# A change to a kernel

A Trainium2 kernel in raw Bass for eight cores. Each change is traced through the code before it is run; then its result is given, and at the end why.

## The inputs

From the reference program:

~~~python
D_MODEL = 1024
BATCH = 8
SEQ = 2048
DEPTH = 4
N_MIXERS = 2
CONV_WIDTH = 3
ML_HEADS = 4
ML_V_DIM = D_MODEL // ML_HEADS
ML_QK_DIM = ML_V_DIM // 2
ML_QK_W = ML_HEADS * ML_QK_DIM
ML_V_W = ML_HEADS * ML_V_DIM
ML_IN_W = 2 * ML_QK_W + 2 * ML_V_W + 2 * ML_HEADS
ML_CHUNK = 64
GATE_SOFTCAP = 15.0
D_FF = ((8 * D_MODEL // 3 + 127) // 128) * 128
EPS = 1e-6
kernel_name = "hybrid_shortconv_mlstm_convffn_adaln"
def setup_inputs(seed: int = 0) -> dict:
    key = jax.random.key(seed)
    ks = jax.random.split(key, 24)
    n_sc = (DEPTH + 1) // 2
    n_ml = DEPTH // 2
    d = D_MODEL
    f32 = jnp.float32
    nrm = lambda k, shape, s: jax.random.normal(k, shape, f32) * s
    return {
        "x": nrm(ks[0], (BATCH, SEQ, d), 1.0),
        "c": nrm(ks[1], (BATCH, d), 1.0),
        "ada_w": nrm(ks[2], (DEPTH, d, 6 * d), 0.2 * d ** -0.5),
        "ada_b": nrm(ks[3], (DEPTH, 6 * d), 0.02),
        "norm_mix_g": 1.0 + nrm(ks[4], (DEPTH, d), 0.05),
        "norm_ffn_g": 1.0 + nrm(ks[5], (DEPTH, d), 0.05),
        "sc_w_in": nrm(ks[6], (n_sc, d, 3 * d), d ** -0.5),
        "sc_conv_w": nrm(ks[7], (n_sc, CONV_WIDTH, d), CONV_WIDTH ** -0.5),
        "sc_w_out": nrm(ks[8], (n_sc, d, d), d ** -0.5),
        "ml_w_in": nrm(ks[9], (n_ml, d, ML_IN_W), d ** -0.5),
        "ml_b_i": nrm(ks[10], (n_ml, ML_HEADS), 0.1),
        "ml_b_f": jnp.linspace(3.0, 6.0, ML_HEADS, dtype=f32)[None, :] + nrm(ks[11], (n_ml, ML_HEADS), 0.1),
        "ml_norm_g": 1.0 + nrm(ks[12], (n_ml, ML_V_W), 0.05),
        "ml_w_out": nrm(ks[13], (n_ml, ML_V_W, d), ML_V_W ** -0.5),
        "ffn_w_up": nrm(ks[14], (DEPTH, d, 2 * D_FF), d ** -0.5),
        "ffn_conv_w": nrm(ks[15], (DEPTH, CONV_WIDTH, 2 * D_FF), CONV_WIDTH ** -0.5),
        "ffn_conv_b": nrm(ks[16], (DEPTH, 2 * D_FF), 0.02),
        "ffn_w_down": nrm(ks[17], (DEPTH, D_FF, d), D_FF ** -0.5),
        "final_norm_g": 1.0 + nrm(ks[18], (d,), 0.05),
    }
~~~

## The kernel

This version passes the check below. Parts that the changes do not touch are left out, as marked.

~~~python
import numpy as np
from contextlib import ExitStack
import concourse.bass as bass
import concourse.mybir as mybir
from concourse.bass_utils import run_bass_kernel_spmd
F32 = mybir.dt.float32
BF16 = mybir.dt.bfloat16
AF = mybir.ActivationFunctionType
ALU = mybir.AluOpType
DT_SIZE = {F32: 4, BF16: 2}
D = 1024
T = 2048
DEPTH = 4
DFF = 2816
NUP = 2 * DFF // 128
NCH = 8
HALF = 1024
TT = 512
# ... lines 19 to 23 left out
W_BYTES = 71680
ML_IN = 3080
PL = 320
P_ADAB, P_NMG, P_NFG, P_MIX, P_FCW, P_FCB = 0, 48, 56, 64, 136, 268
P_C = DEPTH * PL
P_FNG = P_C + 8
NP_COLS = P_FNG + 8
# ... lines 31 to 36 left out
def ap_ranges(ap):
# ... lines 38 to 51 left out
    if n_outer > 256:
        hi = sum((c - 1) * abs(s) for s, c in free) + 1
# ... lines 54 to 64 left out
class Sched:
# ... lines 66 to 119 left out
    def op(self, eng, fn, reads=(), writes=(), mark=True, dma=None, extra_deps=()):
# ... lines 121 to 149 left out
        for k, v in deps.items():
# ... lines 151 to 159 left out
            waits.append((k, v))
        self.ops[eng].append((waits, fn, tok if (mark or dma is not None) else None))
        self.nops += 1
        return tok
    def wait_only(self, eng, toks):
        waits = []
        for k, v in toks:
            if self.seen[eng].get(k, 0) < v:
                self.seen[eng][k] = v
                waits.append((k, v))
        self.ops[eng].append((waits, None, None))
    def act(self, out, in_, func, **kw):
        reads = [in_] + [v for k, v in kw.items() if _isap(v) and k != "accum_out"]
        writes = [out] + ([kw["accum_out"]] if "accum_out" in kw else [])
        return self.op("act", lambda e: e.activation(out=out, in_=in_, func=func, **kw), reads, writes)
    def tt(self, out, in0, in1, op):
        return self.op("dve", lambda e: e.tensor_tensor(out=out, in0=in0, in1=in1, op=op), [in0, in1], [out])
    def tt_pool(self, out, in0, in1, op):
        return self.op("pool", lambda e: e.tensor_tensor(out=out, in0=in0, in1=in1, op=op), [in0, in1], [out])
    def copy_pool(self, out, in_):
        return self.op("pool", lambda e: e.tensor_copy(out=out, in_=in_), [in_], [out])
    def stt(self, out, in0, scalar, in1, op0, op1):
        reads = [in0, in1] + ([scalar] if _isap(scalar) else [])
        return self.op("dve", lambda e: e.scalar_tensor_tensor(out=out, in0=in0, scalar=scalar, in1=in1, op0=op0, op1=op1),
                       reads, [out])
    def ts(self, out, in0, s1, s2, op0, op1=None):
        reads = [in0] + [s for s in (s1, s2) if _isap(s)]
        if op1 is None:
            return self.op("dve", lambda e: e.tensor_scalar(out=out, in0=in0, scalar1=s1, scalar2=None, op0=op0), reads, [out])
        return self.op("dve", lambda e: e.tensor_scalar(out=out, in0=in0, scalar1=s1, scalar2=s2, op0=op0, op1=op1), reads, [out])
# ... lines 190 to 201 left out
    def mm(self, out, lhsT, rhs, start, stop, mark):
        return self.op("pe", lambda e: e.matmul(out, lhsT=lhsT, rhs=rhs, start=start, stop=stop),
                       [lhsT, rhs], [out], mark=mark)
    def group(self, out, lhs_list, rhs_list):
        n = len(lhs_list)
        for k in range(n):
            self.mm(out, lhs_list[k], rhs_list[k], k == 0, k == n - 1, k == n - 1)
    def transpose(self, out, in_, ident):
        return self.op("pe", lambda e: e.transpose(out, in_, ident), [in_, ident], [out])
    def dma(self, eng, out, in_, sem, writes=None, after=()):
        w = writes if writes is not None else ([] if _is_dram(out) else [out])
        r = [] if _is_dram(in_) else [in_]
        return self.op(eng, lambda e: e.dma_start(out=out, in_=in_), r, w, dma=sem, extra_deps=after)
# ... lines 215 to 235 left out
def build_program(layer_ids, final_norm=True):
    nl = len(layer_ids)
# ... lines 238 to 240 left out
    dr = {}
    dr["xT"] = nc.dram_tensor("xT", [D, T], F32, kind="ExternalInput").ap()
    dr["params"] = nc.dram_tensor("params", [128, NP_COLS], F32, kind="ExternalInput").ap()
    dr["consts"] = nc.dram_tensor("consts", [128, 512], F32, kind="ExternalInput").ap()
    dr["ada_w"] = nc.dram_tensor("ada_w", [nl, D, 6 * D], F32, kind="ExternalInput").ap()
    dr["ada_t"] = nc.dram_tensor("ada_t", [nl, 6 * D, D], F32, kind="ExternalInput").ap()
    dr["c_rows"] = nc.dram_tensor("c_rows", [128, D], F32, kind="ExternalInput").ap()
    dr["ffn_w_up"] = nc.dram_tensor("ffn_w_up", [nl, D, 2 * DFF], F32, kind="ExternalInput").ap()
    dr["ffn_w_down"] = nc.dram_tensor("ffn_w_down", [nl, DFF, D], F32, kind="ExternalInput").ap()
    if sc_layers:
        dr["sc_w_in"] = nc.dram_tensor("sc_w_in", [len(sc_layers), D, 3 * D], F32, kind="ExternalInput").ap()
        dr["sc_w_out"] = nc.dram_tensor("sc_w_out", [len(sc_layers), D, D], F32, kind="ExternalInput").ap()
    if ml_layers:
        dr["ml_w_in"] = nc.dram_tensor("ml_w_in", [len(ml_layers), D, ML_IN], F32, kind="ExternalInput").ap()
        dr["ml_w_out"] = nc.dram_tensor("ml_w_out", [len(ml_layers), D, D], F32, kind="ExternalInput").ap()
    yT = nc.dram_tensor("yT", [D, T], F32, kind="ExternalOutput").ap()
    with ExitStack() as es:
        S = Sched(nc, es)
        def sb(name, shape, dt):
            return es.enter_context(nc.sbuf_tensor(name, shape, dt))
        x_sb = sb("x_sb", [128, NCH, T], F32)
        h_sb = sb("h_sb", [128, 2, NCH, HALF], BF16)
        work = sb("work", [128, W_BYTES // 2], BF16)
        ring = sb("ring", [128, NS, NCH, 512], BF16)
        params = sb("params_sb", [128, NP_COLS], F32)
        consts = sb("consts_sb", [128, 256], F32)
        ident_bf = sb("ident_bf", [128, 128], BF16)
        ones_bf = sb("ones_bf", [128, 128], BF16)
# ... lines 269 to 275 left out
        ps = es.enter_context(nc.psum_tensor("ps", [128, 8, 512], F32))
# ... lines 277 to 279 left out
        def view(t, boff, shape, dt):
            n = 1
            for s in shape:
                n *= s
            nb = n * DT_SIZE[dt]
            a = t[:, boff // 2:(boff + nb) // 2]
            if dt != BF16:
                a = a.bitcast(dt)
            if len(shape) == 1:
                return a
            names = " ".join("d%d" % i for i in range(len(shape)))
            kw = {"d%d" % i: shape[i] for i in range(len(shape) - 1)}
            return a.rearrange("p (%s) -> p %s" % (names, names), **kw)
# ... lines 293 to 304 left out
        actv = cv_([22, HALF], BF16)
# ... lines 306 to 308 left out
        rs_v = cv_([2, 512], F32)
# ... lines 310 to 317 left out
        yb_sc = cv_([NCH, HALF], BF16)
        cv_ = Carver(0)
        yb_ml = cv_([8, 8, 128], BF16)
# ... lines 321 to 345 left out
        ld_sem = [S.dma_sem("ld%d" % i) for i in range(4 * NCH)]
# ... lines 347 to 351 left out
        crow_sem = S.dma_sem("crow")
        S.dma("sp", params[:, :], dr["params"], misc_sem)
        S.dma("sp", consts[:, 0:128], dr["consts"][:, 128:256], misc2_sem)
        S.dma("sp", consts[:, 128:256], dr["consts"][:, 384:512], cst_sem[0])
        S.dma("pool", ident_bf[:, :], dr["consts"][:, 0:128], cst_sem[1])
        S.dma("pool", ones_bf[:, :], dr["consts"][:, 384:512], cst_sem[2])
        xTv = dr["xT"].rearrange("(c p) t -> p c t", p=128)
        gates = ((), [(ring_sem[0], 16)], [(ring_sem[2], 32)], [(ring_sem[2], 32)])
        for n in range(4):
            for c in range(NCH):
                hs = slice(n * TT, (n + 1) * TT)
                S.dma("sp", x_sb[:, c, hs], xTv[:, c, hs], ld_sem[NCH * n + c], after=gates[n])
        for h in range(HEADS):
            S.copy(tri4[:, h, :], tri_f)
        S.act(condT[:, :], params[:, P_C:P_C + 8], AF.Silu)
        c_tmp = view(work, 45056, [D], F32)
        S.dma("sp", c_tmp, dr["c_rows"], crow_sem)
        blocks = []
        state = {"issued": 0, "consumed": 0}
        def issue_next():
            i = state["issued"]
            src, kc, ncols = blocks[i]
            s = i % NS
            if kc < 0:
                dst = ring[:, s, :, :].rearrange("p k n -> p (k n)").rearrange("p (m k) -> p m k", m=4)
                S.dma("pool", dst, src, ring_sem[s], writes=[ring[:, s, :, :]])
            elif isinstance(src, tuple):
                for n, part in enumerate(src):
                    cs = slice(n * ncols, (n + 1) * ncols)
                    S.dma("pool", ring[:, s, 0:kc, cs], part, (ring_sem, ring2_sem)[n][s], writes=[ring[:, s, :, cs]])
            else:
                S.dma("pool", ring[:, s, 0:kc, 0:ncols], src, ring_sem[s], writes=[ring[:, s, :, :]])
            state["issued"] += 1
        def wblock(w_ap, r0, nrows, c0, ncols):
            src = w_ap[r0:r0 + nrows, c0:c0 + ncols].rearrange("(kc p) n -> p kc n", p=128)
            blocks.append((src, nrows // 128, ncols))
            return len(blocks) - 1
        def wblock_rows(w_ap, r0):
            src = w_ap[r0:r0 + 512, :].rearrange("(m p) k -> p m k", p=128)
            blocks.append((src, -1, 1024))
            return len(blocks) - 1
        def wblock_two(w_ap, c0s, n):
            src = tuple(w_ap[0:D, c0:c0 + n].rearrange("(kc p) n -> p kc n", p=128) for c0 in c0s)
            blocks.append((src, D // 128, n))
            return len(blocks) - 1
        def use_block(bi, hold=0):
            assert bi == state["consumed"], (bi, state["consumed"])
            while state["issued"] < min(len(blocks), bi + NS - hold):
                issue_next()
            state["consumed"] += 1
            return ring[:, bi % NS, :, :]
        def done_block(bi):
            while state["issued"] < min(len(blocks), bi + 1 + NS):
                issue_next()
# ... lines 406 to 417 left out
        def next_bank():
            b = min(BANKS, key=lambda p: bank_use[p])
            touch(b)
            return ps[:, b, :]
        def pcol(col):
            return params[:, col:col + 1]
        def wchunks(slot, m, nk=NCH):
            return [slot[:, k, m * 128:(m + 1) * 128] for k in range(nk)]
        def hcols(hf, sl):
            return [h_sb[:, hf, k, sl] for k in range(NCH)]
        def ada_parts(li):
            l = layer_ids[li]
            slot_l = l % 2
            pb = l * PL
            psa = ps[:, 4, 448:496]
            def reg(j, on_dve=False):
                if on_dve:
                    return wblock_rows(dr["ada_t"][li], j * 512)
                return wblock(dr["ada_w"][li], 0, D, j * 512, 512)
            def consume(j, bi):
                slot = use_block(bi)
                for m in range(4):
                    q = 4 * j + m
                    S.group(psa[:, q:q + 1], wchunks(slot, m), [condT[:, k:k + 1] for k in range(NCH)])
                done_block(bi)
                finish(j, psa)
            def consume_dve(j, bi):
                slot = use_block(bi).rearrange("p k n -> p (k n)").rearrange("p (m k) -> p m k", m=4)
                def one(m):
                    q = 4 * j + m
                    S.stt_acc(slot[:, m, :], slot[:, m, :], cond_b, mods[:, slot_l, q:q + 1])
                    if m == 3:
                        done_block(bi)
                return [lambda m=m: one(m) for m in range(4)] + [lambda: finish(j, mods[:, slot_l, :])]
            def finish(j, src):
                lo, hi = 4 * j, 4 * j + 4
                S.tt(mods[:, slot_l, lo:hi], src[:, lo:hi], params[:, pb + P_ADAB + lo:pb + P_ADAB + hi], ALU.add)
                a8 = mods[:, slot_l, hi - 8:hi]
                if j in (3, 9):
                    pg = P_NMG if j == 3 else P_NFG
                    S.stt(a8, a8, 1.0, params[:, pb + pg:pb + pg + 8], ALU.add, ALU.mult)
                if j in (5, 11):
                    S.ts(a8, a8, 1.0, None, ALU.add)
            return reg, consume, consume_dve
        ada0 = ada_parts(0)
        def ada_head():
# ... lines 464 to 475 stand in the diff
            S.act(rsv, rsv, AF.Exp, scale=-0.5)
        def apply_step(hf, t2, c, gm_ap, sh_ap, on_pool=False):
            tok = slice(hf * HALF + t2 * TT, hf * HALF + (t2 + 1) * TT)
            tn = tmpn_v[:, c % 2, :]
            S.stt(tn, x_sb[:, c, tok], gm_ap[:, c:c + 1], rs_v[:, t2, :], ALU.mult, ALU.mult)
            dst = h_sb[:, hf, c, t2 * TT:(t2 + 1) * TT]
            if on_pool:
                S.ts_pool(dst, tn, sh_ap[:, c:c + 1], 1.0, ALU.add, ALU.mult)
            else:
                S.act(dst, tn, AF.Identity, bias=sh_ap[:, c:c + 1], scale=1.0)
        def norm_direct(hf, t2, dst):
            tok = slice(hf * HALF + t2 * TT, hf * HALF + (t2 + 1) * TT)
            for c in range(NCH):
                S.act(dst(c), x_sb[:, c, tok], AF.Square)
# ... lines 490 to 495 stand in the diff
            tok = slice(hf * HALF + t2 * TT, hf * HALF + (t2 + 1) * TT)
            xs = x_sb[:, c, tok]
            S.stt(xs, xs, params[:, P_FNG + c:P_FNG + c + 1], rs_v[:, t2, :], ALU.mult, ALU.mult)
        yTv = yT.rearrange("(c p) t -> p c t", p=128)
        stores = []
        def store(c, lo, hi):
            stores.append(S.dma("sp", yTv[:, c, lo:hi], x_sb[:, c, lo:hi], st_sem))
        def final_sum(t2):
            pn = next_bank()
            S.group(pn, [ones_bf[:, :]] * NCH, [h_sb[:, 1, c, t2 * TT:(t2 + 1) * TT] for c in range(NCH)])
            rstd_from(pn, rs_v[:, t2, :])
        class Side:
            def __init__(self, hf, gm_ap=None, sh_ap=None, dve_sum=False, pool_add=False):
                self.a, self.b = [], []
                self.dve_sum = dve_sum
                for t2 in range(2):
                    for c in range(NCH):
# ... lines 513 to 522 left out
            def square(self, hf, t2, c):
# ... lines 524 to 526 left out
                else:
                    S.act(tmpn_v[:, c % 2, :], x_sb[:, c, tok], AF.Square)
                    add = S.tt if self.dve_sum else S.tt_pool
# ... lines 530 to 536 left out
            def tick_b(self):
                if self.a:
                    self.a.pop(0)()
                elif self.b:
                    self.b.pop(0)()
            def rest(self):
                while self.a or self.b:
                    self.tick_b()
        def xupdate(pb_ap, mc, hf, t2, gate_ap):
            tok = slice(hf * HALF + t2 * TT, hf * HALF + (t2 + 1) * TT)
            xs = x_sb[:, mc, tok]
            S.stt(xs, pb_ap, gate_ap[:, mc:mc + 1], xs, ALU.mult, ALU.add)
        def conv3(dst, src, w_cols):
            w0, w1, w2 = w_cols
            n = HALF
            S.ts(dst, src[:, 2:2 + n], w2, None, ALU.mult)
            S.stt(dst, src[:, 1:1 + n], w1, dst, ALU.mult, ALU.add)
            S.stt(dst, src[:, 0:n], w0, dst, ALU.mult, ALU.add)
        def halo_in(dst2, halo_ap, hf):
            if hf == 0:
# ... lines 557 to 564 stand in the diff
                    for m in range(4):
                        mc = 4 * cg + m
                        pb_ap = next_bank()
                        S.group(pb_ap, wchunks(slots[cg], m), [rhs_fn(k, t2) for k in range(NCH)])
                        xupdate(pb_ap, mc, hf, t2, gate)
# ... lines 570 to 576 stand in the diff
            l = layer_ids[li]
            j = sc_layers.index(l)
            pb = l * PL
            w_in = dr["sc_w_in"][j]
            seq = []
            first = li == 0 and hf == 0
            naj = [0]
            def with_ada(entry):
                aj = None
                if li == 0:
                    aj = ({2: 4, 4: 5} if hf == 0 else {0: 6, 1: 7, 2: 8, 3: 9}).get(naj[0])
                naj[0] += 1
                seq.append(entry + (aj, None if aj is None else ada0[0](aj)))
            for i in range(2):
                for a in range(2):
                    f0 = 4 * i + 2 * a
# ... lines 593 to 598 stand in the diff
                    ngrp[0] += 1
                    if li == 0 and (ngrp[0] > 27 if first else ngrp[0] > 14):
                        side.tick_b()
                    elif li > 0 and (kind != "a" or ngrp[0] % 2 == 0):
                        side.tick_b()
                for kind, f0, bi, aj, abi in seq:
                    slot = use_block(bi)
                    if kind == "a" and first and f0 == 0:
                        halo_in(sc_pr[:, 0, 0:2], halo_pr[:, 0, :], hf)
                        halo_in(sc_pr[:, 1, 0:2], halo_pr[:, 1, :], hf)
# ... lines 609 to 617 stand in the diff
                                        o = 2 * part + n
                                        S.mm(pbs[n], slot[:, k, o * 128:(o + 1) * 128], h_sb[:, hf, k, hs], k == 0, k == NCH - 1, k == NCH - 1)
                                for m in range(2):
                                    if part == 0:
                                        S.act(sc_gc[:, m, hs], pbs[m], AF.Copy)
                                    else:
                                        S.tt(sc_pr[:, m, 2 + t2 * TT:2 + (t2 + 1) * TT], pbs[m], sc_gc[:, m, hs], ALU.mult)
                        for m in range(2):
                            conv3(sc_cv[:, m, :], sc_pr[:, m, :], [pcol(pb + P_MIX + jj * 8 + m) for jj in range(3)])
                            S.copy(halo_pr[:, m, :], sc_pr[:, m, 1024:1026])
                        ngrp[0] += 8
                    elif kind == "a":
                        for m2 in range(2):
# ... lines 631 to 633 left out
                            for t2 in range(2):
                                hs = slice(t2 * TT, (t2 + 1) * TT)
                                pb_ap = next_bank()
                                S.group(pb_ap, wchunks(slot, m2), hcols(hf, hs))
                                S.act(sc_gc[:, m, hs], pb_ap, AF.Copy)
                                tick("a")
                            for t2 in range(2):
                                pb_ap = next_bank()
                                S.group(pb_ap, wchunks(slot, 2 + m2), hcols(hf, slice(t2 * TT, (t2 + 1) * TT)))
                                S.tt(sc_pr[:, m, 2 + t2 * TT:2 + (t2 + 1) * TT], pb_ap, sc_gc[:, m, t2 * TT:(t2 + 1) * TT], ALU.mult)
                                tick("a")
                            conv3(sc_cv[:, m, :], sc_pr[:, m, :], [pcol(pb + P_MIX + jj * 8 + f) for jj in range(3)])
                            S.copy(halo_pr[:, f, :], sc_pr[:, m, 1024:1026])
                    else:
                        for m in range(4):
                            for t2 in range(2):
                                hs = slice(t2 * TT, (t2 + 1) * TT)
                                pb_ap = next_bank()
                                S.group(pb_ap, wchunks(slot, m), hcols(hf, hs))
                                S.tt(yb_sc[:, f0 + m, hs], pb_ap, sc_cv[:, m, hs], ALU.mult)
                                tick("b")
# ... lines 655 to 661 stand in the diff
            pb = l * PL
            w_up = dr["ffn_w_up"][li]
            w_dn = dr["ffn_w_down"][li]
            todo = []
            if li == 0 and hf == 0:
# ... lines 667 to 678 stand in the diff
                nblk[0] += 1
                extra = None
                if nblk[0] in spots and todo:
                    a, aj = todo.pop(0)
                    extra = (a, aj, a[0](aj, spots[nblk[0]]), spots[nblk[0]])
                seq.append((entry, extra))
            for i in range(6):
                ncols = 512 if i < 5 else 256
                with_ada(("v", i, ncols, wblock(w_up, 0, D, DFF + 512 * i, ncols)))
                with_ada(("g", i, ncols, wblock(w_up, 0, D, 512 * i, ncols)))
            nup = len(seq)
            tail = li + 1 == nl and hf == 1
# ... lines 691 to 712 left out
            def run():
# ... lines 714 to 716 left out
                if tail:
                    for i in range(2):
                        dst = h_sb[:, 0, 4 * i:4 * i + 4, :].rearrange("p c n -> p (c n)").rearrange("p (k n) -> p k n", k=8)
                        S.dma("pool", dst, w_dn[i * 1024:(i + 1) * 1024, 0:512].rearrange("(kc p) n -> p kc n", p=128), dn_sem[i])
# ... lines 721 to 735 left out
                for (kind, i, ncols, bi), extra in seq[:nup]:
                    slot = use_block(bi, hold=1 if ada_q else 0)
                    for m in range(ncols // 128):
# ... lines 739 to 743 left out
                        for t2 in range(2):
                            hs = slice(t2 * TT, (t2 + 1) * TT)
# ... lines 746 to 748 left out
                        if hf == 0:
                            S.act(acc, psf[:, o:o + 1024], AF.Identity, scale=w2, bias=bc)
                        else:
                            for e in range(2):
                                S.act(acc[:, e:e + 1], psf[:, o + e:o + e + 1], AF.Identity, scale=w2, bias=corr_u[:, q, e:e + 1])
                            S.act(acc[:, 2:1024], psf[:, o + 2:o + 1024], AF.Identity, scale=w2, bias=bc)
                        if hf == 0:
                            S.act(halo_u[:, :, q], psf[:, o + 1022:o + 1024], AF.Copy)
                        flush()
                        S.stt(acc[:, 1:1024], psf[:, o:o + 1023], w1, acc[:, 1:1024], ALU.mult, ALU.add)
                        S.stt(acc[:, 2:1024], psf[:, o:o + 1022], w0, acc[:, 2:1024], ALU.mult, ALU.add)
                        if kind == "g":
                            pend.append((acc, accv[:, m, :], jj))
                            if i > 0:
                                side.tick_a()
                    done_block(bi)
                    ada_step(extra)
                flush()
# ... lines 767 to 815 stand in the diff
                    for m in range(4):
                        mc = 4 * cg + m
                        for t2 in range(2):
                            hs = slice(t2 * TT, (t2 + 1) * TT)
                            pb_ap = next_bank()
                            S.group(pb_ap, wchunks(slot, m, nk), [actv[:, kb * 8 + k, hs] for k in range(nk)])
                            xupdate(pb_ap, mc, hf, t2, gate)
                            ada_tick()
                            if t2 == 1:
                                side.tick_b()
                    done_block(bi)
                    ada_step(extra)
                side.rest()
            return run
        def mlstm_phase(li, hf, md, side):
            l = layer_ids[li]
            j = ml_layers.index(l)
# ... lines 833 to 849 stand in the diff
                        S.memset(t, 0.0)
                    S.memset(sig[:, 0, :], 0.0)
                else:
                    S.copy(sig[:, 0, :], sig[:, 8, :])
                slot = use_block(b_g)
                pg = next_bank()[:, 0:64]
                for c8 in range(8):
                    S.group(pg[:, c8 * 8:(c8 + 1) * 8], hcols(hf, slice(c8 * 128, (c8 + 1) * 128)),
                            [slot[:, k, 0:8] for k in range(NCH)])
                done_block(b_g)
                S.tt(G1, pg, params[:, pb + P_MIX + 8:pb + P_MIX + 72], ALU.add)
                S.act(TH.rearrange("p c g -> p (c g)"), G1, AF.Tanh, scale=1.0 / 15.0)
                S.act(E4, TH[:, :, 4:8], AF.Exp, scale=-15.0)
                S.act(Lp, E4, AF.Ln, bias=one_col, scale=1.0)
                S.ts(IGt, TH[:, :, 0:4], 15.0, None, ALU.mult)
                def proj_dmajor(which, slot):
                    for m in range(HEADS):
                        for t2 in range(2):
                            hs = slice(t2 * TT, (t2 + 1) * TT)
                            pb_ap = next_bank()
                            S.group(pb_ap, wchunks(slot, m), hcols(hf, hs))
                            d_ = yb_ml[:, t2 * 4:(t2 + 1) * 4, (m if which == "q" else 4 + m), :]
                            src = pb_ap.rearrange("p (a b) -> p a b", a=4)
                            S.act(d_, src, AF.Copy, scale=(DK ** -0.5 if which == "q" else 1.0))
                            side.tick_b()
                            if which == "q":
# ... lines 876 to 883 stand in the diff
                S.mm(ps[:, 4, 64:96], tri_f, Lf, True, True, True)
                S.mm(ps[:, 4, 96:128], ones_f, Lf, True, True, True)
                S.ts(sig[:, 1:9, :], ptot, 0.5, None, ALU.mult)
                S.tt(X3[:, 0], pcum, sig[:, 1:9, :], ALU.subtract)
                S.tt(X3[:, 1], IGt, X3[:, 0], ALU.add)
                S.stt(X3[:, 2], sig[:, 1:9, :], -1.0, sig[:, 0:8, :], ALU.mult, ALU.subtract)
                S.act(EX.rearrange("p a c h -> p (a c h)"), X3.rearrange("p a c h -> p (a c h)"), AF.Exp)
                S.copy(exb, EX[:, 1])
# ... lines 892 to 898 stand in the diff
                pT = ps[:, 1, :].bitcast(BF16)
                pNum = ps[:, 2:4, :].rearrange("p b (h v) -> p (b h) v", h=2)
                pSm = ps[:, 4, :]
                pP = ps[:, 5, :].rearrange("p (h v) -> p h v", h=2)
                vb = [0]
                def cbf_step(c, h):
                    S.ts_pool(Cbf[:, h, :], C32[:, h, :], EX[:, 2, c, h:h + 1], 1.0, ALU.mult, ALU.mult)
                def nbf_step(c):
                    S.tt(nbf, n32, EX[:, 2, c, :], ALU.mult)
                def step_s(c):
                    for h in range(HEADS):
                        S.mm(pS[:, h, :], yb_ml[:, c, 4 + h, :], yb_ml[:, c, h, :], True, True, h == HEADS - 1)
                    S.tt(AT[:, c % 2], pS, tri4[:, :, :], ALU.mult)
                def step_k(c):
                    for h in range(HEADS):
                        S.transpose(pT[:, h * 128:(h + 1) * 128], yb_ml[:, c, 4 + h, :], ident_bf[:, :])
                    S.act(KT[:, c % 2].rearrange("p h d -> p (h d)"), pT[:, 0:512], AF.Copy)
                def step_v(c, i):
                    pb_ap = ps[:, 6 + vb[0] % 2, :]
# ... lines 918 to 945 left out
                def step_o(n):
                    t2, m = n // 8, n % 8
                    pb_ap = ps[:, 6 + vb[0] % 2, :]
# ... lines 949 to 953 left out
                def step_p(c, i):
                    for hh in range(2):
                        h = 2 * i + hh
                        S.mm(pP[:, hh, :], KT[:, c % 2, h, :], VS[:, c % 3, h, :], True, True, hh == 1)
                    if i == 1:
                        for h in range(HEADS):
                            S.mm(pSm[:, 4 + h:5 + h], KT[:, c % 2, h, :], exb[:, c, h:h + 1], True, True, h == HEADS - 1)
                    for hh in range(2):
                        h = 2 * i + hh
                        S.stt(C32[:, h, :], C32[:, h, :], EX[:, 2, c, h:h + 1], pP[:, hh, :], ALU.mult, ALU.add)
                        if c < 7:
                            cbf_step(c + 1, h)
                    if i == 1:
                        S.tt(n32, n32, EX[:, 2, c, :], ALU.mult)
                        S.tt(n32, n32, pSm[:, 4:8], ALU.add)
                        if c < 7:
                            nbf_step(c + 1)
# ... lines 971 to 983 left out
                def o_group():
                    step_o(n_o[0])
                    n_o[0] += 1
                for c in range(8):
                    if c < 7:
                        step_s(c + 1)
                        step_v(c + 1, 0)
                        if c == 6:
                            done_block(b_v[0])
                    else:
                        o_group()
# ... lines 995 to 1003 stand in the diff
                    if c < 7:
                        step_v(c + 1, 1)
# ... lines 1006 to 1012 stand in the diff
                    side.tick_b()
                for bi in b_o:
                    done_block(bi)
                for b in (5, 0, 1, 2, 3):
# ... lines 1017 to 1023 stand in the diff
        S.memset(eps_col[:, :], EPS)
        S.memset(one_col[:, :], 1.0)
        mhalf = sb("mhalf", [128, HEADS], F32)
        S.memset(mhalf[:, :], -0.5)
        mhalf = mhalf[:, :]
        eps_col = eps_col[:, :]
        one_col = one_col[:, :]
        def norm_cols(l, which):
            md = mods[:, l % 2, :]
            return (md[:, 8:16], md[:, 0:8]) if which == 1 else (md[:, 32:40], md[:, 24:32])
        sequence = [ada_head()]
        for li, l in enumerate(layer_ids):
            md = mods[:, l % 2, :]
            mixer = shortconv_phase if l % 2 == 0 else mlstm_phase
            ml = l % 2 == 1
            sequence.append(mixer(li, 0, md, Side(1, *norm_cols(l, 1), dve_sum=True, pool_add=ml)))
            sequence.append(mixer(li, 1, md, Side(0, *norm_cols(l, 2), dve_sum=True, pool_add=ml)))
            last = li + 1 == nl
            for hf in range(2):
                if hf == 0:
                    side = Side(1, *norm_cols(l, 2))
                elif not last:
                    side = Side(0, *norm_cols(layer_ids[li + 1], 1))
                else:
                    side = Side(0)
# ... lines 1049 to 1051 left out
        S.wait_only("sp", [stores[-1]])
# ... lines 1053 to 1132 left out
~~~

## The check

Each version is built for the chip and then run in the instruction-level simulator with its race detector on. The run must end, and the outputs must be finite and agree with the reference within bounds. A version can fail by a data race, a semaphore race, a deadlock, NaN or inf, wrong values, a read of memory that it has not written, or a refusal by the build. The simulator fills memory that was never written with NaN and refuses most reads of bytes that still belong to an earlier tile.

## Change 1, to the kernel above

~~~diff
--- before.py
+++ after.py
@@ -464,12 +464,14 @@
             bis = [ada0[0](j) for j in range(4)]
             def run():
                 norm_stats(0, 0)
+                pre_step(0)
                 for j, bi in enumerate(bis):
-                    if j == 3:
+                    if j == 2:
                         norm_stats(0, 1)
+                        pre_step(1)
                     ada0[1](j, bi)
-                for c in range(NCH):
-                    apply_step(0, 0, c, *norm_cols(layer_ids[0], 1))
+                for t2 in range(2):
+                    post_step(t2, *norm_cols(layer_ids[0], 1))
             return run
         def rstd_from(pn, rsv):
             S.act(rsv, pn, AF.Ln, scale=1.0 / D, bias=eps_col)
@@ -490,6 +492,18 @@
             pn = next_bank()
             S.group(pn, [ones_bf[:, :]] * NCH, [dst(c) for c in range(NCH)])
             rstd_from(pn, rs_v[:, t2, :])
+        xr_v = view(work, 26624, [NCH, HALF], F32)
+        def pre_step(t2):
+            for c in range(NCH):
+                S.tt(xr_v[:, c, t2 * TT:(t2 + 1) * TT], x_sb[:, c, t2 * TT:(t2 + 1) * TT], rs_v[:, t2, :], ALU.mult)
+        def post_step(t2, gm_ap, sh_ap):
+            for c in range(NCH):
+                dst = h_sb[:, 0, c, t2 * TT:(t2 + 1) * TT]
+                src = xr_v[:, c, t2 * TT:(t2 + 1) * TT]
+                if c % 3 == 2:
+                    S.act(dst, src, AF.Identity, scale=gm_ap[:, c:c + 1], bias=sh_ap[:, c:c + 1])
+                else:
+                    S.ts(dst, src, gm_ap[:, c:c + 1], sh_ap[:, c:c + 1], ALU.mult, ALU.add)
         def norm_stats(hf, t2):
             norm_direct(hf, t2, lambda c: h_sb[:, hf, c, t2 * TT:(t2 + 1) * TT])
         def final_step(hf, t2, c):
@@ -557,8 +571,14 @@
                 S.memset(dst2, 0.0)
             else:
                 S.copy(dst2, halo_ap)
-        def outproj(wo, hf, md, side, rhs_fn, hooks=()):
+        def guest_block(li, hf):
+            if not 1 <= li < nl - 1:
+                return None
+            a = ada_parts(li + 1)
+            return (a, hf, a[0](hf, True))
+        def outproj(wo, hf, md, side, rhs_fn, hooks=(), guest=None):
             gate = md[:, 16:24]
+            guest_q = []
             slots = [use_block(bi, hold=i) for i, bi in enumerate(wo)]
             for t2 in range(2):
                 for cg in range(2):
@@ -570,7 +590,14 @@
                         if t2 * 8 + mc < len(hooks) and hooks[t2 * 8 + mc]:
                             hooks[t2 * 8 + mc]()
                         side.tick_b()
+                        if guest and (t2, mc) == (1, 2):
+                            guest_q = guest[0][2](guest[1], guest[2])
+                        for _ in range(2):
+                            if guest_q:
+                                guest_q.pop(0)()
             side.rest()
+            for q_ in guest_q:
+                q_()
             for bi in wo:
                 done_block(bi)
         def shortconv_phase(li, hf, md, side):
@@ -593,6 +620,7 @@
                     with_ada(("a", f0, wblock_two(w_in, (D + f0 * 128, 2 * D + f0 * 128), 256)))
                 with_ada(("b", 4 * i, wblock(w_in, 0, D, 512 * i, 512)))
             wo = [wblock(dr["sc_w_out"][j], 0, D, 512 * cg, 512) for cg in range(2)]
+            guest = guest_block(li, hf)
             def run():
                 ngrp = [0]
                 def tick(kind):
@@ -609,9 +637,6 @@
                         for part in range(2):
                             for t2 in range(2):
                                 hs = slice(t2 * TT, (t2 + 1) * TT)
-                                if part == 0 and t2 == 1:
-                                    for k in range(NCH):
-                                        apply_step(0, 1, k, *norm_cols(l, 1))
                                 pbs = [next_bank() for _ in range(2)]
                                 for k in range(NCH):
                                     for n in range(2):
@@ -655,7 +680,7 @@
                     done_block(bi)
                     if abi is not None:
                         ada0[1](aj, abi)
-                outproj(wo, hf, md, side, lambda k, t2: yb_sc[:, k, t2 * TT:(t2 + 1) * TT])
+                outproj(wo, hf, md, side, lambda k, t2: yb_sc[:, k, t2 * TT:(t2 + 1) * TT], guest=guest)
             return run
         def ffn_phase(li, hf, md, ada_li, side):
             l = layer_ids[li]
@@ -667,12 +692,11 @@
                 todo += [(ada0, 10), (ada0, 11)]
             if ada_li is not None:
                 ada = ada_parts(ada_li[0])
-                n0 = 4 if ada_li[1] == 6 and li == 0 else ada_li[1]
-                n1 = 4 if ada_li[1] == 0 and li == 0 else ada_li[1] + 6
-                if n1 == 12 and li == 0:
-                    n1 = 10
-                todo += [(ada, n) for n in range(n0, n1)]
-            spots = {4: False, 8: False, 13: True, 14: True, 15: True, 16: True}
+                if li == 0:
+                    todo += [(ada, n) for n in (range(0, 3) if hf == 0 else range(3, 8))]
+                else:
+                    todo += [(ada, n) for n in (range(2, 7) if hf == 0 else range(7, 12))]
+            spots = {4: False, 8: False, 13: True, 14: True, 16: True}
             seq = []
             nblk = [0]
             def with_ada(entry):
@@ -767,49 +791,53 @@
                 gate = md[:, 40:48]
                 if tail:
                     slots = early + [use_block(seq[nup + i][0][3], hold=i) for i in range(4)]
-                    for t2 in range(2):
-                        hs = slice(t2 * TT, (t2 + 1) * TT)
-                        def wt(mc, k):
-                            return slots[3 * (mc // 4) + k // 8][:, k % 8, (mc % 4) * 128:(mc % 4 + 1) * 128]
-                        if t2 == 0:
+                    tiles = ((0, 512), (512, 768), (768, 1024))
+                    def wt(mc, k):
+                        return slots[3 * (mc // 4) + k // 8][:, k % 8, (mc % 4) * 128:(mc % 4 + 1) * 128]
+                    def rs_of(lo, hi):
+                        return rs_v.rearrange("p t n -> p (t n)")[:, lo:hi]
+                    def tile_sum(lo, hi):
+                        pn = next_bank()[:, 0:hi - lo]
+                        S.group(pn, [ones_bf[:, :]] * NCH, [h_sb[:, 1, c, lo:hi] for c in range(NCH)])
+                        rstd_from(pn, rs_of(lo, hi))
+                    def tile_final(c, lo, hi):
+                        xs = x_sb[:, c, HALF + lo:HALF + hi]
+                        S.stt(xs, xs, params[:, P_FNG + c:P_FNG + c + 1], rs_of(lo, hi), ALU.mult, ALU.mult)
+                        store(c, HALF + lo, HALF + hi)
+                    for n, (lo, hi) in enumerate(tiles):
+                        if n == 0:
                             pbs = [next_bank() for _ in range(3)]
-                            for lo, hi in ((0, 18), (18, 22)):
+                            for k0, k1 in ((0, 18), (18, 22)):
                                 for mc in range(3):
-                                    for k in range(lo, hi):
-                                        S.mm(pbs[mc], wt(mc, k), actv[:, k, hs], k == 0, k == 21, k == 21)
+                                    for k in range(k0, k1):
+                                        S.mm(pbs[mc], wt(mc, k), actv[:, k, lo:hi], k == 0, k == 21, k == 21)
                         for mc in range(NCH):
-                            if t2 == 0 and mc < 3:
+                            if n == 0 and mc < 3:
                                 pb_ap = pbs[mc]
                             else:
-                                pb_ap = next_bank()
-                                S.group(pb_ap, [wt(mc, k) for k in range(22)], [actv[:, k, hs] for k in range(22)])
-                            xupdate(pb_ap, mc, hf, t2, gate)
-                            S.act(h_sb[:, 1, mc, hs], x_sb[:, mc, HALF + t2 * TT:HALF + (t2 + 1) * TT], AF.Square)
-                            if t2 == 0:
+                                pb_ap = next_bank()[:, 0:hi - lo]
+                                S.group(pb_ap, [wt(mc, k) for k in range(22)], [actv[:, k, lo:hi] for k in range(22)])
+                            xs = x_sb[:, mc, HALF + lo:HALF + hi]
+                            S.stt(xs, pb_ap, gate[:, mc:mc + 1], xs, ALU.mult, ALU.add)
+                            S.act(h_sb[:, 1, mc, lo:hi], xs, AF.Square)
+                            if n == 0:
                                 for _ in range(3):
                                     side.tick_b()
-                            else:
-                                if mc == 0:
-                                    side.rest()
+                            elif mc == 0:
+                                side.rest()
+                                if n == 1:
                                     for c in range(NCH):
                                         store(c, 0, HALF)
-                                    final_sum(0)
-                                else:
-                                    final_step(1, 0, mc - 1)
-                                    store(mc - 1, HALF, HALF + TT)
-                                if mc == 4:
-                                    S.act(x_sb[:, mc, HALF + TT:T], x_sb[:, mc, HALF + TT:T], AF.Copy, scale=pcol(P_FNG + mc))
-                    final_sum(1)
-                    final_step(1, 0, NCH - 1)
-                    store(NCH - 1, HALF, HALF + TT)
-                    for mc in (4, 0, 1, 2, 3, 5, 6, 7):
-                        if mc != 4:
-                            final_step(1, 1, mc)
-                        else:
-                            xs = x_sb[:, mc, HALF + TT:T]
-                            S.tt_pool(xs, xs, rs_v[:, 1, :], ALU.mult)
-                    for mc in (0, 1, 4, 2, 3, 5, 6, 7):
-                        store(mc, HALF + TT, T)
+                                tile_sum(*tiles[n - 1])
+                            else:
+                                tile_final(mc - 1, *tiles[n - 1])
+                        if n == 2:
+                            tile_final(NCH - 1, *tiles[1])
+                        elif n == 1:
+                            tile_final(NCH - 1, *tiles[0])
+                    tile_sum(*tiles[2])
+                    for c in range(NCH):
+                        tile_final(c, *tiles[2])
                     return
                 for di, ((cg, kb, nk, bi), extra) in enumerate(seq[nup:]):
                     slot = use_block(bi, hold=1 if ada_q else 0)
@@ -833,17 +861,17 @@
             pb = l * PL
             w_in = dr["ml_w_in"][j]
             b_g = wblock(w_in, 0, D, 3072, 8)
-            late = ada_parts(li) if li == 1 and hf == 1 else None
+            late = ada_parts(li) if li == 1 else None
             b_late = []
             b_q = wblock(w_in, 0, D, 0, 512)
-            if late:
-                b_late.append(late[0](10))
             b_k = wblock(w_in, 0, D, 512, 512)
             if late:
-                b_late.append(late[0](11))
+                for n in range(2):
+                    b_late.append(late[0](8 + 2 * hf + n))
             b_v = [wblock(w_in, 0, D, 1024 + 512 * i, 512) for i in range(2)]
             b_o = [wblock(w_in, 0, D, 2048 + 512 * i, 512) for i in range(2)]
             wo = [wblock(dr["ml_w_out"][j], 0, D, 512 * cg, 512) for cg in range(2)]
+            guest = guest_block(li, hf)
             def run():
                 if hf == 0:
                     for t in (C32, Cbf, n32, nbf):
@@ -876,8 +904,6 @@
                                 side.tick_b()
                 proj_dmajor("q", use_block(b_q))
                 done_block(b_q)
-                if late:
-                    late[1](10, b_late[0])
                 pcum = ps[:, 4, 64:96].rearrange("p (c h) -> p c h", c=8)
                 ptot = ps[:, 4, 96:128].rearrange("p (c h) -> p c h", c=8)
                 Lf = Lp.rearrange("p c h -> p (c h)")
@@ -892,7 +918,8 @@
                 proj_dmajor("k", use_block(b_k))
                 done_block(b_k)
                 if late:
-                    late[1](11, b_late[1])
+                    for n in range(2):
+                        late[1](8 + 2 * hf + n, b_late[n])
                 v_slot = [use_block(b_v[0]), use_block(b_v[1], hold=1)]
                 o_slot = [use_block(b_o[0], hold=2), use_block(b_o[1], hold=3)]
                 pS = ps[:, 0, :].rearrange("p (h t) -> p h t", h=HEADS)
@@ -995,9 +1022,12 @@
                         step_t(3)
                     step_num(c)
                     post_a(c)
-                    if c > 0:
+                    if 0 < c < 7:
                         o_group()
-                    step_p(c, 0)
+                    if c < 7 or hf == 0:
+                        step_p(c, 0)
+                    if c == 7:
+                        o_group()
                     if 4 <= c < 7:
                         step_t(c - 4)
                     post_b(c)
@@ -1006,7 +1036,8 @@
                         if c == 6:
                             done_block(b_v[1])
                         step_k(c + 1)
-                    step_p(c, 1)
+                    if c < 7 or hf == 0:
+                        step_p(c, 1)
                     post_c(c)
                     o_group()
                     side.tick_b()
@@ -1017,7 +1048,7 @@
                     touch(b)
                 hooks = [(lambda c=c: step_t(c, None)) for c in range(4, 8)]
                 hooks = [h_ for hk in hooks for h_ in (hk, None)]
-                outproj(wo, hf, md, side, lambda k, t2: yb_ml[:, t2 * 4:(t2 + 1) * 4, k, :], hooks)
+                outproj(wo, hf, md, side, lambda k, t2: yb_ml[:, t2 * 4:(t2 + 1) * 4, k, :], hooks, guest)
             return run
         eps_col = sb("eps_col", [128, 1], F32)
         one_col = sb("one_col", [128, 1], F32)
~~~

### Trace

1. Hunks in order.
- `ada_head`: `pre_step(0)`, then `norm_stats(0,1)` and `pre_step(1)` at j == 2, then `post_step` for both t2. Touches `xr_v`, `rs_v`, `h_sb[:,0]`.
- `xr_v`: F32 view of `work` at byte 26624, with its two helper functions.
- `guest_block`, `outproj(..., guest)`: one more ring block per mixer half for li 1 and 2, consumed on DVE during the projection.
- `shortconv_phase`: registers the guest after `wo`, drops the inner `apply_step(0, 1, k)`.
- `ffn_phase`: new `todo` ranges, spot 15 removed.
- Tail: three token tiles 512/256/256; the pool multiply and the ACT scale go away.
- `mlstm_phase`: `late` for both halves, two ada blocks after k, guest after `wo`.
- Step loop: `o_group` moved, `step_p` skipped at c == 7 of half 1.

2. Head. `xr_v` takes 8·1024·4 = 32768 bytes, 26624 to 59392 of 71680. It covers `c_tmp` at 45056 to 49152. Is `c_tmp` overwritten before its use? Its reader and the offset of `rs_v` are in left-out lines, so neither point can be settled from the print. Who writes `xr_v`? `pre_step(t2)` writes all eight chunks of each half of the columns, and `post_step(t2)` reads the same ones. `rs_v[:, t2, :]` comes from `norm_stats` just before. `gm_ap` is columns 8:16 and `sh_ap` 0:8, so j 0 to 3 are needed, and all four are consumed before `post_step`. The removed `apply_step(0,1,k)` is replaced, since t2 = 1 is now written in the head. `S.ts` takes two F32 pointer scalars of one dtype, as the Trainium skill's Vector engine page requires. The operands are SBUF, so the engines are legal.

3. Ada coverage. Layer 0: 0–3 in the head, 4–5 and 6–9 in the shortconv halves, 10–11 in FFN half 0 at spots 4 and 8. Layer 1: `range(0,3)` at spots 13, 14, 16, then `range(3,8)` in half 1, then `8 + 2 * hf + n` gives 8, 9 and 10, 11 in the mLSTM halves. Layers 2 and 3: guests 0 and 1, then 2–6 and 7–11. Five todo entries meet five spots each time. Is j = 3 of layer 1 ready for the next norm? It is consumed after block 4 of FFN half 1, and the applying `tick_b` calls come in the down projection. The `j in (3, 9)` and `j in (5, 11)` fixes find their partner j already finished. The coverage is complete.

4. Ring contract. `use_block(bi, hold)` issues `while state["issued"] < min(len(blocks), bi + NS - hold)`, and a block i lands in slot `i % NS`. With hold 0 the last block issued is bi + NS − 1, which sits in the slot of bi − 1. So hold 0 is right only if bi − 1 is no longer to be read; every older block still in use must be counted in `hold`.

5. In `outproj`, let `wo` be blocks w and w+1; the guest is registered right after, as w+2. `slots = [use_block(bi, hold=i) ...]`: for w, issued reaches w + NS; for w+1 with hold 1, the bound is w + 1 + NS − 1 = w + NS, so nothing more is issued. Neither slot is touched; both stay live until the `done_block` loop at the end.

6. At `(t2, mc) == (1, 2)` the call `guest[0][2](guest[1], guest[2])` is `consume_dve(hf, w+2)`. Its first line is `slot = use_block(bi)`, with hold 0. The assertion holds, as consumed is w+2. The bound becomes w + 2 + NS, so blocks w + NS and w + NS + 1 are issued. Their slots are w % NS and (w + 1) % NS, exactly the two `wo` slots. Could `len(blocks)` stop it? Phases register their blocks while `sequence` is built, and after li 1 or 2 whole FFN halves follow, so the list is much longer than w + NS + 1 for a ring of this kind.

7. What is still to be read then? The loop is t2, then cg, then m. At t2 = 1, mc = 2 has already done its group. mc = 3 still uses `wchunks(slots[0], 3)` and mc 4 to 7 use `wchunks(slots[1], m)`, all traced after the two DMAs. `S.dma` declares `writes=[ring[:, s, :, :]]` (or the column halves), and `S.mm` lists `lhsT` as a read.

8. Does the tracking turn this into a race or a wait for ever? The DMA is recorded after the earlier matmul reads and before the later ones, so the printed read and write lists order it both ways: the refill waits for the group of mc ≤ 2 at t2 = 1 and earlier uses, and mc = 3 waits for the refill. The refill depends on nothing later, so no cycle appears. The matmuls of mc 3 to 7 then multiply by the weights of w + NS and w + NS + 1, upcoming blocks, in place of `ml_w_out` or `sc_w_out`.

9. Size of the error. The values are other bf16 weights of ordinary scale, so they stay finite. `xupdate` adds them to `x_sb` with a gate that `S.ts(a8, a8, 1.0, None, ALU.add)` centres near 1. That is five of eight channel chunks over 512 tokens of each half, in layers 1 and 2, and it runs on through the rest of the network.

10. Step 3 counted the guest block's own data, which is right: `stt_acc` reads w+2 in its own slot, and `done_block(w+2)` comes after the fourth `one(m)`. The queue also drains: from mc 2 on, two closures per group cover five closures by mc 4. The damage is only to `wo`.

11. Other places, briefly. In mLSTM the block order q, k, late two, v matches consumption, and `late` uses bank 4 columns 448:496 in closed groups after `pcum` and `ptot` were formed. Skipping `step_p` at c == 7 of half 1 drops a state update that half 0 of the next mLSTM layer resets by memset. In the tail, `tile_sum` reads squares written by `S.act(h_sb[:, 1, mc, lo:hi], ...)` for the previous tile, and `side.rest()` precedes the first overwriting of `rs_v`.

12. Weighing. The hidden extents in step 2 are open but prove nothing. The refill of live `wo` slots follows from printed lines on every schedule, with ordering kept, so the forecast is finite outputs outside the bounds.

Verdict before the run: it gives wrong values (chance of passing: 4 in 100).

### Result

The version deadlocked.

~~~text
DeadlockException: Deadlock detected!
simulate(): machine quiescent with 5 timeline(s) still parked — deadlock:
  Core 0: SP waits for PL, PL waits for PE, PE waits for DVE, DVE waits for SP.
  Core 0: SP is stuck at I-29482 (EventSemaphore, just before kernel.py:214): ring2 (Sem107) is 16 and must be >= 32. PL I-27107 (DMACopy, kernel.py:214) would add 16, but comes 6 instructions after I-27101, where PL is stuck; 62 more instructions would add to it.
  Core 0: PL is stuck at I-27101 (EventSemaphore, just before kernel.py:214): s_pe (Sem100) is 5 and must be >= 7. PE I-105 (Matmult, kernel.py:203) would add 1, but comes 9 instructions after I-96, where PE is stuck; 2353 more instructions would add to it.
  Core 0: PE is stuck at I-96 (EventSemaphore, just before kernel.py:203): s_dve (Sem101) is 12 and must be >= 16. DVE I-17282 (TensorTensor, kernel.py:176) would add 1, but comes 1 instruction after I-17281, where DVE is stuck; 2642 more instructions would add to it.
  Core 0: DVE is stuck at I-17281 (EventSemaphore, just before kernel.py:176): crow (Sem153) is 0 and must be >= 16. SP I-29499 (DMACopy, kernel.py:214) would add 16, but comes 17 instructions after I-29482, where SP is stuck.
  Core 0: ACT is stuck at I-22661 (EventSemaphore, just before kernel.py:174): s_pe (Sem100) is 5 and must be >= 10. PE I-105 (Matmult, kernel.py:203) would add 1, but comes 9 instructions after I-96, where PE is stuck; 2353 more instructions would add to it.
~~~

## Trying a fix

DVE has 12 counts: likely four `tri4` copies, three memsets, five `pre_step(0)` products. Chunk 5 writes `xr_v` bytes 47104 to 49152, inside `c_tmp`, so it waits for crow. SP's crow load follows x loads gated on `(ring_sem[2], 32)`. That refill needs PE past ada block 2; PE first needs `finish(0)`, count 16. The line `xr_v = view(work, 26624, ...)` closes the cycle. ACT's wait for 10 shows no ACT reader of `c_tmp` yet, so loading crow earlier would likely let `xr_v` destroy it. `xr_v` can be made disjoint: bytes 12288 to 45056 end where `c_tmp` starts. Steps 6 to 8 also hold: the guest needs hold 2, and its `done_block`, reached at mc 3, must follow those of `wo`.

~~~diff
--- before.py
+++ after.py
@@ -442,10 +442,10 @@
                 done_block(bi)
                 finish(j, psa)
-            def consume_dve(j, bi):
-                slot = use_block(bi).rearrange("p k n -> p (k n)").rearrange("p (m k) -> p m k", m=4)
+            def consume_dve(j, bi, hold=0):
+                slot = use_block(bi, hold).rearrange("p k n -> p (k n)").rearrange("p (m k) -> p m k", m=4)
                 def one(m):
                     q = 4 * j + m
                     S.stt_acc(slot[:, m, :], slot[:, m, :], cond_b, mods[:, slot_l, q:q + 1])
-                    if m == 3:
+                    if m == 3 and not hold:
                         done_block(bi)
                 return [lambda m=m: one(m) for m in range(4)] + [lambda: finish(j, mods[:, slot_l, :])]
@@ -493,5 +493,5 @@
             S.group(pn, [ones_bf[:, :]] * NCH, [dst(c) for c in range(NCH)])
             rstd_from(pn, rs_v[:, t2, :])
-        xr_v = view(work, 26624, [NCH, HALF], F32)
+        xr_v = view(work, 12288, [NCH, HALF], F32)
         def pre_step(t2):
             for c in range(NCH):
@@ -592,5 +592,5 @@
                         side.tick_b()
                         if guest and (t2, mc) == (1, 2):
-                            guest_q = guest[0][2](guest[1], guest[2])
+                            guest_q = guest[0][2](guest[1], guest[2], 2)
                         for _ in range(2):
                             if guest_q:
@@ -601,4 +601,6 @@
             for bi in wo:
                 done_block(bi)
+            if guest:
+                done_block(guest[2])
         def shortconv_phase(li, hf, md, side):
             l = layer_ids[li]
~~~

`pre_step` no longer touches `c_tmp`, so DVE reaches `finish(0)` without crow and the ring refill can open the gated loads. The guest requests nothing beyond w + NS, and all three slots are released after the last projection group. The main risk is the left-out layout: `rs_v` is carved after the 45056 bytes of `actv`, so it likely lies above the new range. Hidden readers of `cond_b` and the reordered mLSTM steps remain smaller risks. A pass is likely. Chance of passing: 77 in 100.

The patched version passed the check.

The run confirms that the patched version ends within bounds; it was not run on a chip. The patch cures the cycle and keeps all parts of the change. It gives up the early release of the guest's slot, now freed with the `wo` slots. The choice of byte 12288 rested on a guess at left-out layout lines. The patched run tested the move and the guest's hold together, so it does not prove the guest hunks separately.

## Why change 1 failed

A wait on an in-order queue must not depend, through other engines, on work behind that same wait. Here a write-after-write dependency joined two queues. DVE may not write bytes of `c_tmp` before the load traced earlier has landed, and on SP that load stands behind the gated `x_sb` loads. Before the change the printed head had no DVE write to `work` ahead of ada block 2, so that block could be consumed and open the gates while the `c_rows` load was still queued.

The guest's rule is separate: a block that is consumed while two older ones are still read needs a hold of 2, and no `done_block` of its own before theirs. The waits of the deadlock are real semaphore waits on in-order queues, so a chip would hang too (not run); the Trainium skill's hang page lists unsatisfiable waits as a cause.

The trace in hindsight. Step 2 went wrong. It computed that `xr_v` covers `c_tmp`, then asked only whether data would be lost before its reader and said that neither this nor the offset of `rs_v` "can be settled from the print". Step 12 then set the point aside as open but proving nothing, and so forecast finite outputs for a program that never ends. Most of the ordering question was answerable: the `c_rows` DMA has `c_tmp` as its tracked write, it is traced after the loads with `after=gates[n]`, and gates 2 and 3 need a second fill of ring slot 2, whose first reader is j = 2, traced after `pre_step(0)`. The remaining link, PE waiting before j = 1 for `finish(0)` on DVE, rests on tracking rules in left-out lines, though the bank rule of the Trainium skill's PSUM page points to it. Step 8 found no cycle, but examined only the guest refill.

Steps 6 to 9 named a second fault, the refill of live `wo` slots. By the printed bounds this stands, yet it comes far later than the deadlock, so no run reached it. Step 10 took `done_block(w+2)` after the fourth `one(m)` as harmless. With hold 0 it is, since the `wo` slots are already refilled by then; once the hold is mended, that call would refill them itself. The patched version therefore changes both.

To carry over. When a new buffer is laid over bytes that an already queued DMA will write, follow that DMA's issuing queue for gated transfers ahead of it, and check whether those gates need progress from the engine that now writes the buffer.
